# A change to a kernel

A Trainium2 kernel in Tile. Each change is traced through the code before it is run; then its result is given, and at the end why.

## The inputs

From the reference program:

~~~python
D_MODEL = 1024
BATCH = 1
SEQ = 1024
DEPTH = 2
HEAD_DIM = 64
ROT_DIM = HEAD_DIM // 4
ROPE_THETA = 500000.0
A_HEADS = (D_MODEL // 2) // (2 * HEAD_DIM)
B_HEADS = (D_MODEL // 2) // HEAD_DIM
KV_LORA = D_MODEL // 4
IDX_HEADS = 4
IDX_DIM = 64
TOPK_MAX = 256
QBLOCK = 128
C_WIDTH = D_MODEL // 2
CONV_W = 3
POOL_WINDOWS = (2, 4, 8, 16)
POOL_WIDTH = D_MODEL // 2
POOL_GROUP = POOL_WIDTH // len(POOL_WINDOWS)
MEM_LEN = 256
X_HEADS = 4
X_HEAD_DIM = D_MODEL // 8
D_FF = 4 * D_MODEL
EPS = 1e-6
N_EVEN = (DEPTH + 1) // 2
N_ODD = DEPTH // 2
EVEN_SPLITS = (A_HEADS * 2 * HEAD_DIM, A_HEADS * 2 * HEAD_DIM, A_HEADS * 2 * HEAD_DIM,
               B_HEADS * HEAD_DIM, KV_LORA, IDX_HEADS * IDX_DIM, IDX_DIM, IDX_HEADS)
EVEN_IN = sum(EVEN_SPLITS)
ODD_SPLITS = (C_WIDTH, C_WIDTH, C_WIDTH, POOL_WIDTH)
ODD_IN = sum(ODD_SPLITS)
kernel_name = 'hybrid_diff_dsa_conv_pool_trunk'
~~~

The reference program's inputs, by name, type and shape:

~~~text
x: float32 [1, 1024, 1024]
mem: float32 [1, 256, 1024]
positions: int32 [1, 1024]
g_mix: float32 [2, 1024]
g_xattn: float32 [2, 1024]
g_mem: float32 [2, 1024]
g_mlp: float32 [2, 1024]
wq_x: float32 [2, 1024, 512]
wkv_x: float32 [2, 1024, 1024]
gq_x: float32 [2, 128]
gk_x: float32 [2, 128]
wo_x: float32 [2, 512, 1024]
w_up: float32 [2, 1024, 4096]
w_down: float32 [2, 4096, 1024]
w_in_e: float32 [1, 1024, 2628]
gq_a: float32 [1, 64]
gk_a: float32 [1, 64]
lam_q1: float32 [1, 64]
lam_k1: float32 [1, 64]
lam_q2: float32 [1, 64]
lam_k2: float32 [1, 64]
g_sub_a: float32 [1, 128]
g_kv_b: float32 [1, 256]
w_kv_up_b: float32 [1, 256, 1024]
gq_b: float32 [1, 64]
gk_b: float32 [1, 64]
g_kidx: float32 [1, 64]
w_out_e: float32 [1, 1024, 1024]
w_in_o: float32 [1, 1024, 2048]
conv_w: float32 [1, 3, 512]
w_pool: float32 [1, 4, 128, 128]
pool_scale: float32 [1, 512]
w_out_o: float32 [1, 1024, 1024]
~~~

## The kernel

This version passes the check below. Parts that the changes do not touch are left out, as marked.

~~~python
from contextlib import ExitStack
import numpy as np
import concourse.bass as bass
import concourse.tile as tile
from concourse import mybir
from concourse.masks import make_identity
F32 = mybir.dt.float32
F32R = mybir.dt.float32r
BF = mybir.dt.bfloat16
I32 = mybir.dt.int32
AF = mybir.ActivationFunctionType
ALU = mybir.AluOpType
# ... lines 13 to 15 left out
P = 128
D = 1024
S = 1024
NC = D // P
NT = S // P
# ... lines 21 to 25 left out
NF = 16
GP = 4
# ... lines 28 to 44 left out
def body(tc, x, mem, positions, g_mix, g_xattn, g_mem, g_mlp, wq_x, wkv_x, gq_x, gk_x,
# ... lines 46 to 50 left out
    V = nc.vector
# ... lines 52 to 57 left out
    def pool(name, space=None, st=top, bufs=1, **kw):
        if space is not None:
            kw["space"] = space
        return st.enter_context(tc.tile_pool(name=name, bufs=bufs, **kw))
# ... lines 62 to 78 left out
    row = 0
# ... lines 80 to 94 left out
    def split(src, H, L, scale=None, E=None):
        if scale is None:
            act(H, src, AF.Copy)
            (E or V).tensor_sub(L, src, H.bitcast(F32))
        else:
            act(H, src, AF.Copy, scale=scale)
            V.scalar_tensor_tensor(L, src, scale, H.bitcast(F32), op0=ALU.mult, op1=ALU.subtract)
    def zero(o, like):
        V.tensor_scalar(o, like, BIG, 0.0, op0=ALU.is_gt, op1=ALU.mult)
    def mm3(ps, a, b, first, last, more=False):
        (aH, aL), (bH, bL) = a, b
        nc.tensor.matmul(ps, aH, bH, start=first, stop=False, skip_group_check=more)
        nc.tensor.matmul(ps, aH, bL, start=False, stop=False, skip_group_check=more)
        nc.tensor.matmul(ps, aL, bH, start=False, stop=last, skip_group_check=more)
    def newton(o, v, y, t, eps):
        V.scalar_tensor_tensor(t, v, eps, y, op0=ALU.add, op1=ALU.mult)
        V.scalar_tensor_tensor(t, t, -0.5, y, op0=ALU.mult, op1=ALU.mult)
        V.scalar_tensor_tensor(o, t, 1.5, y, op0=ALU.add, op1=ALU.mult)
# ... lines 113 to 118 left out
    xTd = dr.tile([NC, P, S], F32, name="xTd")
    qkvd = dr.tile([S, 8, 3, P], F32, name="qkvd")
    mkvd = dr.tile([2, 2, P, 1024], F32, name="mkvd")
    ud = dr.tile([2, NF, 7, P, 512], F32, name="ud")
    def mk_w(st, n):
        wp = pool("wp", st=st, reuse_waits="tile")
        def wraw(name):
            return wp.tile([P, 1024], F32, name=name, tag="wr", bufs=2)
        def wpair(name):
            return (wp.tile([P, 1024], F32R, name=name + "h", tag="wh", bufs=n),
                    wp.tile([P, 1024], F32R, name=name + "l", tag="wl", bufs=n))
        def wunit(src, a, b, name, E=None, HL=None):
            raw = wraw(name + "r")
            nc.sync.dma_start(raw[:, :a * b].rearrange("p (a b) -> p a b", a=a), src)
            if HL is None:
                HL = wpair(name)
            H, L = HL
            split(raw[:, :a * b], H[:, :a * b], L[:, :a * b], E=E)
            return (H[:, :a * b].rearrange("p (a b) -> p a b", a=a),
                    L[:, :a * b].rearrange("p (a b) -> p a b", a=a))
        return wunit, wraw, wpair
    def kcols(w, c0, n):
        return w.rearrange("(c p) n -> p c n", p=P)[:, :, c0:c0 + n]
# ... lines 142 to 156 left out
    p1 = ExitStack()
    lp = pool("p1", st=p1)
# ... lines 159 to 161 left out
    opp = pool("op1", st=p1)
    psp = pool("ps1", PSUM, st=p1)
    wunit, _, _ = mk_w(p1, 4)
    def mm(name):
        return psp.tile([P, 512], F32, name=name, tag="mm", bufs=8)
    def op(name):
        return opp.tile([P, HW_], F32R, name=name, tag="op", bufs=32)
    def tmp(name, dt=F32):
        return lp.tile([P, 512], dt, name=name, tag="tmp", bufs=4)
# ... lines 171 to 176 left out
    def widx_in(k0, k1):
        widx.append(wunit(kcols(w_in_e[0], 2304, 324)[:, k0:k1, :], k1 - k0, 324, "wi", V))
    pg = mm("pg")
# ... lines 180 to 193 left out
    xg = [[None] * NC for _ in range(2)]
    def prep_x(hf):
        for c in range(NC):
            ps = mm("xtp")
            for i in range(4):
                nc.tensor.transpose(ps[:, i * P:(i + 1) * P], xs[4 * hf + i][:, c * P:(c + 1) * P], ident)
            H, L = op("xgH"), op("xgL")
            split(ps, H, L, gc("g_mix", c))
            xg[hf][c] = (H, L)
            xc = tmp("xc")
# ... lines 204 to 208 left out
            yield 0.9
# ... lines 210 to 216 left out
    def idx_proj(hf, prep):
        ps = [mm("pidx") for _ in range(4)]
        for c in range(NC):
            next(prep)
            H, L = xg[hf][c]
            wH, wL = widx[c // 3]
            for i in range(4):
                sl = slice(i * P, (i + 1) * P)
                mm3(ps[i][:, :324], (H[:, sl], L[:, sl]), (wH[:, c % 3, :], wL[:, c % 3, :]), c == 0, c == NC - 1)
            yield 2.5
# ... lines 227 to 232 left out
    pg = mm("pg")
# ... lines 234 to 237 left out
    def rope(E, v, t0, nt, nh, tag):
# ... lines 239 to 243 left out
        if n > 64:
            ts_ = [tmp("rp")[:, :n] for i in range(4)]
# ... lines 246 to 271 left out
    V.tensor_scalar(nn, nn, MAGIC, None, op0=ALU.add)
    V.tensor_scalar(nn, nn, MAGIC, None, op0=ALU.subtract)
    for cc, src in ((c1, ang), (c2, rr), (c3, rr), (c4, rr)):
        V.scalar_tensor_tensor(rr, nn, -cc, src, op0=ALU.mult, op1=ALU.add)
    V.tensor_scalar(rr, rr, 0.5, None, op0=ALU.mult)
    r2 = lp.tile([P, NT, 8], F32, name="r2", tag="qky", bufs=4)
    V.tensor_mul(r2, rr, rr)
    def horner(o, cs):
        V.tensor_scalar(o, r2, cs[-1], cs[-2], op0=ALU.mult, op1=ALU.add)
        for cc in cs[-3::-1]:
            V.tensor_mul(o, o, r2)
            V.tensor_scalar(o, o, cc, None, op0=ALU.add)
# ... lines 284 to 289 left out
    V.scalar_tensor_tensor(sinT, nn, 2.0, rr, op0=ALU.mult, op1=ALU.mult)
    V.scalar_tensor_tensor(cosT, nn, -2.0, nn, op0=ALU.mult, op1=ALU.mult)
    V.tensor_scalar(cosT, cosT, 1.0, None, op0=ALU.add)
# ... lines 293 to 308 left out
    V.tensor_reduce(le[:, 0:1], l1, axis=AX.X, op=ALU.add)
    V.tensor_reduce(le[:, 1:2], l3, axis=AX.X, op=ALU.add)
    act(le, le, AF.Exp)
    V.tensor_sub(lam, le[:, 0:1], le[:, 1:2])
    V.tensor_scalar(lam, lam, LAM_INIT, -1.0, op0=ALU.add, op1=ALU.mult)
# ... lines 314 to 317 left out
    def idx_fin(hf):
        sl = slice(4 * hf, 4 * hf + 4)
        kiv = idxs[:, sl, 256:320]
        ksq = tmp("ksq")[:, :256].rearrange("p (a b) -> p a b", a=4)
        act(ksq, kiv, AF.Square)
        V.tensor_reduce(ki_ms[:, sl], ksq, axis=AX.X, op=ALU.add)
# ... lines 324 to 329 left out
    def kit(hf):
        ps = mm("kitp")
# ... lines 332 to 354 left out
    COL = {i: k for k, i in enumerate(DV + AC)}
    ND = len(DV)
    kact = sm("kact", [P, NS])
    def topk():
# ... lines 359 to 366 left out
        def q_tr(t):
            qs, qT = qTs[t]
            for j in range(2):
                ps = mm("qitp")
# ... lines 371 to 378 left out
        yield 10.
        kit(1)
        q_tr(2)
        yield 1.
        for t in range(2, NT):
# ... lines 384 to 386 left out
            for k0 in range(0, ext, 512):
# ... lines 388 to 390 left out
                dst = iview(t)[:, k0:k0 + kn]
                for h in range(4):
                    ps = mm("isc")
# ... lines 394 to 396 left out
                    rl = tmp("rl")
                    act(rl[:, :kn], ps[:, k0 - m0:k0 - m0 + kn], AF.Relu)
                    wi = idxs[:, t, 320 + h:321 + h]
                    if h == 0:
                        V.tensor_scalar(dst, rl[:, :kn], wi, None, op0=ALU.mult)
                    else:
                        V.scalar_tensor_tensor(dst, rl[:, :kn], wi, dst, op0=ALU.mult, op1=ALU.add)
# ... lines 404 to 408 left out
                    yield 0.6
# ... lines 410 to 413 left out
        yield 1.
        for i in range(NS):
            c = COL[i]
            V.tensor_scalar(jnk()[:, :EXT[i + 2]], iview(i + 2), 0.0, None, op0=ALU.is_ge, op1=ALU.add,
# ... lines 418 to 420 left out
            yield 1.
        V.tensor_scalar(sgn, cnt, float(TOPK), None, op0=ALU.is_lt)
        V.tensor_mul(krow, sgn, kext)
        V.tensor_scalar(krow, krow, float(TOPK), None, op0=ALU.add)
        V.tensor_scalar(sgn, sgn, -2.0, 1.0, op0=ALU.mult, op1=ALU.add)
        V.scalar_tensor_tensor(kact, krow, -2.0, kact, op0=ALU.mult, op1=ALU.add)
        for i in range(NS):
            c = COL[i]
            E = G if i % 2 else V
            E.tensor_scalar(iview(i + 2), iview(i + 2), sgn[:, c:c + 1], 1.0, op0=ALU.mult, op1=ALU.mult)
            yield 0.6
        for b in range(30, -1, -1):
# ... lines 433 to 438 left out
            for i in DV:
                c = COL[i]
                V.tensor_scalar(jnk()[:, :EXT[i + 2]], iview(i + 2), cf_[:, c:c + 1], None,
                                op0=ALU.is_ge, op1=ALU.add, accum_out=cnt[:, c:c + 1])
            yield 4.2
# ... lines 444 to 447 left out
        for i in AC:
# ... lines 449 to 453 left out
            V.tensor_tensor_reduce(far, far, iview(t), op0=ALU.add, op1=ALU.min, scale=1.0, scalar=BIG,
                                   accum_out=xthr[:, c:c + 1])
            yield 1.5
        V.tensor_copy(xthr[:, :ND], thr[:, :ND])
        V.tensor_mul(xthr, xthr, sgn)
        for i in range(NS):
# ... lines 460 to 463 left out
            E = G if i % 2 else V
            E.tensor_scalar(v, v, sgn[:, c:c + 1], 1.0, op0=ALU.mult, op1=ALU.mult)
            yield 0.6
        for i in range(NS):
# ... lines 468 to 474 left out
            V.tensor_scalar(gt, v, th, None, op0=ALU.is_gt, op1=ALU.add, accum_out=cnt[:, c:c + 1])
            V.tensor_scalar(eq, v, th, None, op0=ALU.is_equal)
            V.tensor_tensor_scan(v, eq, eq, 0.0, op0=ALU.add, op1=ALU.bypass)
            yield 1.5
            V.tensor_scalar(need[:, c:c + 1], cnt[:, c:c + 1], -1.0, float(TOPK), op0=ALU.mult, op1=ALU.add)
            V.scalar_tensor_tensor(eq, v, need[:, c:c + 1], eq, op0=ALU.is_le, op1=ALU.mult)
            V.scalar_tensor_tensor(gt, gt, -1.0, eq, op0=ALU.add, op1=ALU.add)
            yield 1.5
            act(bias[:, EOFF[t]:EOFF[t] + ext], gt, AF.Copy, scale=-NEG)
            yield 0.5
        tap("bias", bias)
    def w_in(c0, name):
        return lambda E: [wunit(kcols(w_in_e[0], c0, 256)[:, 4 * i:4 * i + 4, :], 4, 256, name, E) for i in range(2)]
    def proj(w, name, evac):
        for t in range(NT):
            hf, i = divmod(t, 4)
            sl = slice(i * P, (i + 1) * P)
            ps = mm(name)[:, :256]
            for c in range(NC):
                H, L = xg[hf][c]
                wH, wL = w[c // 4]
                mm3(ps, (H[:, sl], L[:, sl]), (wH[:, c % 4, :], wL[:, c % 4, :]), c == 0, c == NC - 1)
            evac(ps, t)
            yield 2.6
# ... lines 499 to 501 left out
    def qk_block(mmf, g, j, tabs, h0, scl):
        def run(w):
            ms = lp.tile([P, NT, 4], F32, name="msq", tag="msq", bufs=2)
            def evac(ps, t):
                pv = ps.rearrange("p (h e) -> p h e", h=4)
                sq = lp.tile([P, 4, 64], F32, name="sq", tag="sq", bufs=2)
                act(sq, pv, AF.Square, scale=scl[:, t:t + 1])
                y = lp.tile([P, 4, 64], F32, name="qky", tag="qky", bufs=4)
                V.tensor_mul(y, pv, g[:, None, :].to_broadcast([P, 4, 64]))
                V.tensor_reduce(ms[:, t, :], sq, axis=AX.X, op=ALU.add)
                rope(G, y[:, None, :, :], t, 1, 4, "q")
                nc.sync.dma_start(qkvd[t * P:(t + 1) * P, h0 // 2:h0 // 2 + 2, j, :],
                                    y.rearrange("p (a b) e -> p a (b e)", a=2))
            yield from mmf(w, evac)
            rsqrt(mf, ms, my, mt, 1.0 / 64)
            for tab, k in tabs:
                V.scalar_tensor_tensor(tab[:, :, h0:h0 + 4], mf, k, scl[:, :, None].to_broadcast([P, NT, 4]),
                                       op0=ALU.mult, op1=ALU.mult)
        return run
    def v_block(mmf, u0, scl):
        def run(w):
            def evac(ps, t):
                y = lp.tile([P, 256], F32, name="vy", tag="qky", bufs=4)
                act(y, ps, AF.Copy, scale=scl[:, t:t + 1])
                nc.sync.dma_start(qkvd[t * P:(t + 1) * P, u0:u0 + 2, 2, :],
                                    y.rearrange("p (a b) -> p a b", a=2))
            yield from mmf(w, evac)
        return run
# ... lines 530 to 534 left out
    def ck_block(w):
        ckT.extend([(aux(f"ckH{i}", F32R), aux(f"ckL{i}", F32R)) for i in range(2)])
        todo = []
        def ck_tr():
            t, ck = todo.pop(0)
            ps2 = mm("cktp")
            for j in range(2):
                nc.tensor.transpose(ps2[:, j * P:(j + 1) * P], ck[:, j * P:(j + 1) * P], ident)
            for j in range(2):
                split(ps2[:, j * P:(j + 1) * P], ckT[j][0][:, t * P:(t + 1) * P],
# ... lines 545 to 553 left out
        yield from proj(w, "pck", evac)
# ... lines 555 to 559 left out
    def kv_load():
        for j in range(2):
            H, L = aux("kvH", F32R), aux("kvL", F32R)
            wunit(w_kv_up_b[0, j * P:(j + 1) * P, :].rearrange("p (a n) -> p a n", a=1), 1, D, "kv", G, (H, L))
            kvw.append((H, L))
    def kvproj(c0):
        def f(_, evac):
            for t in range(NT):
                sl = slice(t * P, (t + 1) * P)
                ps = mm("pkv")[:, :256]
                for j in range(2):
                    mm3(ps, (ckT[j][0][:, sl], ckT[j][1][:, sl]), tuple(z[:, c0:c0 + 256] for z in kvw[j]),
                        j == 0, j == 1)
                evac(ps, t)
                yield 0.65
# ... lines 575 to 586 left out
    def mem_tr(l):
        mo = mos[l]
        big = [(aux("mH", F32R), aux("mL", F32R)) for _ in range(2)]
        for c in range(0, NC, 2):
            ps = mm("memtp")
# ... lines 592 to 595 left out
            H, L = big[c // 4]
            for d_ in range(2):
                s_ = slice(256 * d_, 256 * d_ + 256)
                o_ = slice(256 * ((c + d_) % 4), 256 * ((c + d_) % 4) + 256)
                split(ps[:, s_], H[:, o_], L[:, o_], gc("g_mem", l * NC + c + d_))
                mo.append((H[:, o_], L[:, o_]))
    def w_mk(l, h):
        return lambda E: wunit(kcols(wkv_x[l], h * P, P), NC, P, "wk", E)
    def w_mv(l, n):
        return lambda E: [wunit(kcols(wkv_x[l], 512 + n * 256, 256)[:, 4 * i:4 * i + 4, :], 4, 256, "wv", E)
# ... lines 606 to 609 left out
    def mk_block(l, h):
        def run(w):
            if h == 0 and l == 0:
                mem_tr(0)
            mo = mos[l]
            ps = mm("mk")[:, :256]
            for c in range(NC):
                mm3(ps, (w[0][:, c, :], w[1][:, c, :]), mo[c], c == 0, c == NC - 1)
            kk = lp.tile([P, 256], F32, name="mkk", tag="qky", bufs=4)
            sq = lp.tile([P, 256], F32, name="mks", tag="qky", bufs=4)
            act(kk, ps, AF.Copy)
            act(sq, ps, AF.Square)
            def tail():
                pm = mm("mkm")[:, :256]
                nc.tensor.matmul(pm, ones_h, sq, start=True, stop=True)
                y = tmp("mky")[:, :256]
                t2 = tmp("mkt")[:, :256]
                rsqrt(sq, pm, y, t2)
                V.scalar_tensor_tensor(kk, kk, gkq[:, l:l + 1], sq, op0=ALU.mult, op1=ALU.mult)
                nc.sync.dma_start(mkvd[l, 0, :, h * 256:(h + 1) * 256], kk)
            while mtail:
                mtail.pop(0)()
            mtail.append(tail)
            yield 2.6
        return run
    def mv_block(l, n):
        def run(w):
            if n == 1 and l == 0:
                mem_tr(1)
            mo = mos[l]
            for i in range(2):
                ps = mm("mv")[:, :256]
                for c in range(NC):
                    H, L = mo[c]
                    sl = slice(i * P, (i + 1) * P)
                    mm3(ps, (H[:, sl], L[:, sl]), (w[c // 4][0][:, c % 4, :], w[c // 4][1][:, c % 4, :]),
                        c == 0, c == NC - 1)
                vv = tmp("mvv")[:, :256]
                while mtail:
                    mtail.pop(0)()
                act(vv, ps, AF.Copy)
                nc.sync.dma_start(mkvd[l, 1, :, i * 512 + n * 256:i * 512 + (n + 1) * 256], vv)
                yield 2.6
        return run
# ... lines 654 to 670 left out
    def all_blocks():
# ... lines 672 to 674 left out
        for b in range(len(blocks)):
            first.append(("b", b))
            for t in range(NT):
                order.append(("b", b))
                if 1 <= b < 5 and t in (1, 3, 6):
                    m = next(mi)
# ... lines 681 to 685 left out
        w, gens = {}, {}
        def ask():
            nonlocal room
            while first and size[first[0]] <= room:
                k = first.pop(0)
# ... lines 691 to 693 left out
        for k in order:
            if k not in gens:
                gens[k] = (blocks if k[0] == "b" else mems)[k[1]][1](w[k])
            v = next(gens[k])
            left[k] -= 1
            if not left[k]:
                drain(gens[k])
# ... lines 701 to 704 left out
            if k == ("b", 8) and left[k] < 4:
                load(lambda: aux("tok0")[:, :768].rearrange("p (t j e) -> p t j e", t=2, j=3))
            if k[0] == "b" and k[1] >= 7:
                weave(iter((v,)), kv, 1.4)
            yield v
    toks = []
    pairs_ = iter([(u, pr) for u in range(8) for pr in range(4)])
    def load(mk):
        u, pr = next(pairs_, (None, None))
        if u is not None:
            tk = mk()
            nc.sync.dma_start(tk.rearrange("p t j e -> p t (j e)"),
                              qkvd[pr * 256:(pr + 1) * 256, u].rearrange("(t p) j e -> p t (j e)", p=P))
            toks.append(tk)
    def all_kv():
        for run in kvs:
            yield from run(None)
# ... lines 722 to 727 left out
    next(ab)
# ... lines 729 to 736 left out
    p1.close()
    class Stage:
        def __init__(self, gain, row, late=False):
            self.gain, self.row, self.late = gain, row, late
            self.xg = [[None] * NC for _ in range(2)]
            self.rb = [None, None]
            self.acc = [None, None]
        def operand(self, hf, c):
            H, L = op("xgH"), op("xgL")
            split(xT[c][:, hs[hf]], H, L, gc(self.gain, self.row * NC + c))
            self.xg[hf][c] = (H, L)
        def chunk(self, hf, c):
            src = xT[c][:, hs[hf]]
            if not (self.late and hf):
# ... lines 751 to 754 left out
            else:
                sq = tmp("sq")
                act(sq, src, AF.Square)
                G.tensor_add(self.acc[hf], self.acc[hf], sq)
        def fin(self, hf):
            if self.rb[hf] is None:
                ps = mm("ms")
                nc.tensor.matmul(ps, ones_d, self.acc[hf], start=True, stop=True)
                rb = here[1].tile([P, HW_], F32, name="rb", tag="rb", bufs=2)
                y, t2 = tmp("rby"), tmp("rbt")
                rsqrt(rb, ps, y, t2)
                self.rb[hf] = rb
            return self.rb[hf]
        def cols(self, hf):
            if self.rb[hf] is None:
                ps = mm("msc")
# ... lines 771 to 773 left out
                rb, rb2, y, t2 = [lp3.tile([P, 4], F32, name=nm, tag=nm, bufs=2) for nm in ("rbc", "rbc2", "qy", "qt")]
                V.tensor_copy(rb2, ps[:, :4])
                rsqrt(rb, rb2, y, t2)
# ... lines 777 to 779 left out
    def out_proj(wsrc, opnd, K, nxt, ncol, E=None):
        per = ncol // P
        ws = {}
        def wl(n):
            g = n // per
            if g not in ws:
                kk = 1024 // ncol
                ws[g] = [wunit(kcols(wsrc, g * ncol, ncol)[:, i * kk:(i + 1) * kk, :], min(K, kk), ncol, "wo", E)
                         for i in range((K + kk - 1) // kk)]
            kk = 1024 // ncol
            return lambda k: tuple(z[:, k % kk, (n % per) * P:(n % per + 1) * P] for z in ws[g][k // kk])
        def half(hf):
            for n in range(NC):
                if NC // per > 4 and hf and n == 0:
                    ws.clear()
                w = wl(n)
                ps = mm("op")
                for k in range(K):
                    mm3(ps, w(k), opnd[hf][k], k == 0, k == K - 1)
                V.tensor_add(xT[n][:, hs[hf]], xT[n][:, hs[hf]], ps)
                nxt.chunk(hf, n)
                yield 0.64 * K
        half.load = wl
        return half
    mixo = [[None] * NC for _ in range(2)]
    s1 = Stage("g_xattn", 0, True)
    wout = out_proj(w_out_e[0], mixo, NC, s1, P)
    p2 = ExitStack()
    up = pool("p2", st=p2, reuse_waits="tile", side="right")
    p2a = ExitStack()
    ua = pool("p2a", st=p2a, reuse_waits="tile")
    psp2 = pool("ps2", PSUM, st=p2, reuse_waits="tile")
    def pm2(name):
        return psp2.tile([P, 512], F32, name=name, tag="mm", bufs=4)
# ... lines 814 to 816 left out
    gsub = up.tile([P, 1], F32, name="gsub")
    eps_1 = up.tile([P, P], F32, name="eps_1")
# ... lines 819 to 821 left out
    def prep(u, E=G):
        U = units[u] = {}
        U["kq"] = [ua.tile([P, 2, S], F32R, name=nm, tag=f"{nm}{u % 2}") for nm in ("kqH", "kqL")]
        U["v"] = up.tile([P, NT, 2, P], F32R, name="v", tag=f"v{u % 2}")
        vH, vL = [U["v"][:, :, i, :] if u < 4 else U["v"][:, :, :, 64 * i:64 * i + 64] for i in range(2)]
        for pr in range(4):
            tk = toks.pop(0)
            load(lambda: ua.tile([P, 2, 3, P], F32, name="tok", tag="tok", bufs=3))
# ... lines 830 to 835 left out
            yield
# ... lines 837 to 840 left out
            split(ps.rearrange("p (j n) -> p j n", j=2), *[z[:, :, 256 * pr:256 * pr + 256] for z in U["kq"]])
            yield
    steps = [(u, t) for u in range(8) for t in (range(NT) if u < 7 else (6, 7, 4, 5, 2, 3, 0, 1))]
    st_ = {}
    def scores(i):
        u, t = steps[i]
        ext = EXT[t]
        T = st_[i] = dict(p=[])
        for nm in ("mx", "nb", "su"):
            T[nm] = up.tile([P, 2], F32, name=nm, tag=nm, bufs=4)
        kq = units[u]["kq"]
        T["p"] = [up.tile([P, 1024], F32, name="p", tag="p", bufs=9) for c in range(2)]
        mx2 = up.tile([P, 2], F32, name="mx2", tag="mx2", bufs=2) if ext > 512 else None
        for k0 in range(0, ext, 512):
# ... lines 855 to 857 left out
            for n, (a, b) in enumerate(((0, 0), (0, 1), (1, 0))):
# ... lines 859 to 864 left out
            for c in range(2):
                V.tensor_tensor_reduce(T["p"][c][:, k0:k0 + kn], ps[:, c, :kn], mask, op0=ALU.add, op1=ALU.max,
# ... lines 867 to 870 left out
    def exps(i):
        u, t = steps[i]
# ... lines 873 to 877 left out
    def norms(i):
        u, t = steps[i]
# ... lines 880 to 882 left out
        if u < 4:
            dg = DG.setdefault((u, t // 2), None) if t % 2 else up.tile([P, 2, P], F32, name="dg", tag="dg", bufs=3)
# ... lines 885 to 891 left out
        else:
            V.reciprocal(ri, ri)
            for c, p_ in enumerate(T["p"]):
# ... lines 895 to 897 left out
    def combine(i):
        u, t = steps[i]
        T, ext = st_[i], EXT[t]
        if u < 4 and t not in COMB:
            p0, p1_ = T["p"]
            V.scalar_tensor_tensor(p0[:, :ext], p1_[:, :ext], T["su"][:, 1:2], p0[:, :ext],
                                   op0=ALU.mult, op1=ALU.add)
    PT = {}
    PB = {4: 12, 2: 4}
    def groups(i):
        u, t = steps[i]
        return [(h, k0) for h in range(1 if u < 4 else 2) for k0 in range(0, t + 1, 4)]
    def transp(i, h, k0):
        u, t = steps[i]
# ... lines 912 to 914 left out
        if key not in PT:
            kp = min(4, 2 * j + 2 - k0)
            PT[key] = tuple(up.tile([P, kp, 256], F32R, name=nm, tag=f"PT{kp}", bufs=PB[kp]) for nm in ("PH", "PL"))
# ... lines 918 to 921 left out
        ps = pm2("ptp")
# ... lines 923 to 926 left out
        split(sv, PT[key][0][:, :kn, qsl], PT[key][1][:, :kn, qsl])
    def values(i):
        u, t = steps[i]
# ... lines 930 to 936 left out
        dst = mix[u][:, j * 256:(j + 1) * 256]
        if isA:
            for k in range(kn):
                pH, pL = PT[(u, j, 0, k // 4 * 4)]
                mm3(po[:, :256], (v[:, k, 0, :], v[:, k, 1, :]), (pH[:, k % 4, :], pL[:, k % 4, :]),
                    k == 0, k == kn - 1)
            act(dst, po[:, :256], AF.Copy)
        else:
            for h in range(2):
                hs_ = slice(256 * h, 256 * h + 256)
                for k in range(kn):
                    for n, z in enumerate(PT[(u, j, h, k // 4 * 4)]):
# ... lines 949 to 951 left out
                act(dst[here, :], po[here, hs_], AF.Copy)
                V.tensor_add(dst[here, :], dst[here, :], po[there, hs_])
        if isA:
            scr = up.tile([P, 3, 256], F32, name="scr", tag="scr", bufs=2)
            sq, y, t2 = scr[:, 0, :], scr[:, 1, :], scr[:, 2, :]
            G.tensor_mul(sq, dst, dst)
            def fin():
                pn = pm2("an")[:, :256]
                nc.tensor.matmul(pn, ones_h, sq, start=True, stop=False)
                dg = DG.pop((u, j))
# ... lines 962 to 965 left out
                V.tensor_mul(t2, pn, y)
                G.tensor_mul(t2, t2, y)
                G.tensor_scalar(t2, t2, -0.5, 1.5, op0=ALU.mult, op1=ALU.add)
                G.tensor_mul(sq, t2, y)
                V.scalar_tensor_tensor(dst, dst, gsub, sq, op0=ALU.mult, op1=ALU.mult)
# ... lines 971 to 975 left out
    NSTEP = len(steps)
    for i in range(NSTEP + 4):
        if i < NSTEP and i % NT == 0:
            u = steps[i][0]
# ... lines 980 to 982 left out
        if i == NSTEP:
            p2a.close()
            wunit, wraw, wpair = mk_w(top, 4)
            wout.load(0)
            wout.load(1)
# ... lines 988 to 995 left out
        if 0 <= i - 3 < NSTEP and steps[i - 3][1] % 2:
# ... lines 997 to 1001 left out
        next(pg_, None)
        if fins and fins[0][0] <= i - 2:
            fins.pop(0)[1]()
        for h, k0 in gs[nh_:]:
            transp(i - 2, h, k0)
    while fins:
        fins.pop(0)[1]()
    for u in range(8):
        tap(f"mix{u}", mix[u][:, :1024])
    p2.close()
# ... lines 1012 to 1017 left out
    def stage_pool(name, ntmp=6):
        if here[0] is not None:
            here[0].close()
        here[0] = ExitStack()
        here[1] = pool(name, st=here[0], reuse_waits="tile")
        here[2] = ntmp
        return here[1]
    stage_pool("mixout")
    def mm(name):
        return psp3.tile([P, 512], F32, name=name, tag="mm", bufs=8)
    def op(name):
        return opp3.tile([P, HW_], F32R, name=name, tag="op", bufs=40)
    def opf(name):
        return opp3.tile([P, HW_], F32, name=name, tag="op", bufs=40)
    def tmp(name, dt=F32):
        return here[1].tile([P, 512], dt, name=name, tag="tmp", bufs=here[2])
    hs = [slice(0, HW_), slice(HW_, S)]
    xT = [xp.tile([P, S], F32, name=f"xT{c}") for c in range(NC)]
    def x_load(hf, c):
        nc.sync.dma_start(xT[c][:, hs[hf]], xTd[c, :, hs[hf]])
    def mix_split(hf, c):
        H, L = op("mxH"), op("mxL")
        split(mix[c][:, hs[hf]], H, L, E=G if c % 2 else V)
        mixo[hf][c] = (H, L)
    for c in range(NC):
        mix_split(0, c)
        x_load(0, c)
        if c == 3:
            wout.load(2)
    for c, _ in enumerate(wout(0)):
# ... lines 1048 to 1050 left out
    for c in range(NC):
        tap(f"xa{c}", xT[c])
    def cross(l, s, nxt):
        stage_pool(f"cross{l}")
        scale = float(P) ** -0.5
        wq = [wunit(kcols(wq_x[l], h * P, P), NC, P, "wq") for h in range(4)]
        mkv = [[(op("mkvH"), op("mkvL")) for _ in range(2)] for _ in range(2)]
        o = [[None] * 4 for _ in range(2)]
        U = [dict() for _ in range(8)]
        def queries(k, c0, c1):
            hf, h = divmod(k, 4)
            u = U[k]
            if c0 == 0:
                u["ps"] = mm("q")
            for c in range(c0, c1):
                mm3(u["ps"], (wq[h][0][:, c, :], wq[h][1][:, c, :]), s.xg[hf][c], c == 0, c == NC - 1)
            if c1 == NC:
                HL = aux("qHL", F32R)
                u["q"] = (HL[:, :512], HL[:, 512:1024])
                split(u["ps"], *u["q"])
                u["sq"] = tmp("qsq")
                act(u["sq"], u["ps"], AF.Square)
        def norm(k):
            hf = k // 4
            u = U[k]
            rb, rb2 = s.cols(hf)
            pn = mm("qn")
            for t in range(4):
                nc.tensor.matmul(pn[:, t:t + 1], u["sq"][:, t * P:(t + 1) * P], ones_h[:, 0:1], start=True, stop=True)
            f, ms, y, t2 = [lp3.tile([P, 4], F32, name=nm, tag=nm, bufs=2) for nm in ("qf", "qm", "qy", "qt")]
            V.tensor_mul(ms, pn[:, :4], rb2)
            rsqrt(f, ms, y, t2)
            V.scalar_tensor_tensor(f, f, scale, rb, op0=ALU.mult, op1=ALU.mult)
            u["f"] = f
        def scores(k):
            hf, h = divmod(k, 4)
            u = U[k]
            mx = lp3.tile([P, 4], F32, name="xmx", tag="xmx", bufs=2)
            su = lp3.tile([P, 4], F32, name="xsu", tag="xsu", bufs=2)
            kk = tuple(z[:, (h % 2) * 256:(h % 2) * 256 + 256] for z in mkv[0][h // 2])
            pss = []
            for tp in range(2):
                ps = mm("xlg")
                for i in range(2):
                    tsl = slice((2 * tp + i) * P, (2 * tp + i + 1) * P)
                    mm3(ps[:, i * 256:(i + 1) * 256], tuple(z[:, tsl] for z in u["q"]), kk, True, True)
                V.tensor_reduce(mx[:, 2 * tp:2 * tp + 2], ps.rearrange("p (t k) -> p t k", t=2), axis=AX.X, op=ALU.max)
                pss.append(ps)
            u["sm"] = mx, su, pss
        def soft(k):
            u = U[k]
# ... lines 1102 to 1116 left out
        def transp(k):
            u = U[k]
            u["PT"] = []
            for j in range(2):
                ps = mm("xtp")
# ... lines 1122 to 1124 left out
                HL = (op("PH"), op("PL"))
                split(ps, *HL)
                u["PT"].append(HL)
        def values(k):
            hf, h = divmod(k, 4)
            ps = mm("xo")
            for j in range(2):
                mm3(ps, tuple(z[:, h * P:(h + 1) * P] for z in mkv[1][j]), U[k]["PT"][j], j == 0, j == 1)
            if hf:
                o[hf][h] = (op("oH"), op("oL"))
            else:
                HL = aux("oHL", F32R)
                o[hf][h] = (HL[:, :512], HL[:, 512:1024])
            split(ps, *o[hf][h])
        wo = out_proj(wo_x[l], o, 4, nxt, 256)
        W = wo(0)
        late = {1: (0,), 2: (1,), 3: (2, 3, 4)}
        for k in range(12):
            if k < 8:
                queries(k, 0, 3)
            else:
                next(W, None)
# ... lines 1147 to 1149 left out
            for c in late.get(k, ()):
# ... lines 1151 to 1153 left out
            if k < 8:
                queries(k, 3, NC)
            else:
                next(W, None)
            if k == 3:
                for c in range(5, NC):
# ... lines 1160 to 1164 left out
            if k in (0, 1):
                raw = wraw("mkvr")
                nc.sync.dma_start(raw, mkvd[l, k])
                for j in range(2):
                    split(raw[:, j * 512:(j + 1) * 512], *mkv[k][j])
        drain(W)
        first = nxt.first_half()
        for _ in wo(1):
            next(first, None)
        drain(first)
    def pairs(ngroup, first, wsrc, nxt, last=None):
        pend = first(0)
        for g in range(ngroup):
            ops = pend
            rows = wsrc[2 * g * P:2 * (g + 1) * P, :].rearrange("(i p) n -> p i n", p=P)
            w = [wunit(rows[:, :, i * HW_:(i + 1) * HW_], 2, HW_, "wd") for i in range(2)]
            pend = first(g + 1) if g + 1 < ngroup else None
            tail = []
            if g == ngroup - 1:
                if last is not None:
                    last()
                todo = [(hf, n0 + n) for n0 in (0, 4) for hf in range(2) for n in range(4)]
            else:
                todo = [(hf, n) for n in range(NC) for hf in range(2)]
            for hf, n in todo:
                ps = mm("dn")
                for k in range(2):
                    mm3(ps, tuple(z[:, k, (n % 4) * P:(n % 4 + 1) * P] for z in w[n // 4]), ops[k][hf], k == 0, k == 1)
                V.tensor_add(xT[n][:, hs[hf]], xT[n][:, hs[hf]], ps)
                if g == ngroup - 1:
                    tail.append((hf, n))
                    if len(tail) > 1:
                        nxt(*tail.pop(0))
# ... lines 1198 to 1208 stand in the diff
                self.acc[hf] = lp3.tile([P, HW_], F32, name="acc", tag="acc", bufs=2)
                act(self.acc[hf], src, AF.Square)
            else:
                sq = tmp("sq")
                act(sq, src, AF.Square)
                G.tensor_add(self.acc[hf], self.acc[hf], sq)
        def rms(self, hf):
            ps = mm("ms")
            nc.tensor.matmul(ps, ones_d, self.acc[hf], start=True, stop=True)
            rb, y, t2 = tmp("rb"), tmp("rby"), tmp("rbt")
            rsqrt(rb, ps, y, t2)
            return rb
# ... lines 1221 to 1226 stand in the diff
            for j, nm in enumerate(("B11", "B21")):
                for i in range(4):
                    z = self.raw[i][j] = opf("hf")
                    self.norm(z, 0, 4 * j + i, rb)
# ... lines 1231 to 1236 stand in the diff
            self.B[nm][i] = (op("hH"), op("hL"))
# ... lines 1238 to 1246 stand in the diff
            yield
            for i in range(4):
                b22[i] = opf("hf")
                self.norm(b22[i], 1, 4 + i, rb)
                V.tensor_sub(t[i], b22[i], t[i])
                self.operand("T2", i, t[i])
                V.tensor_sub(t[i], self.raw[i][1], t[i])
            yield
            for i in range(4):
                self.operand("B22", i, b22[i])
            yield
            for i in range(4):
                V.tensor_sub(b12[i], b22[i], b12[i])
                self.operand("T3", i, b12[i])
            yield
# ... lines 1262 to 1299 stand in the diff
            split(f2, *u2)
            half = lambda u, k: tuple(z[:, k * 512:(k + 1) * 512] for z in u)
            W[p] = dict(S1=h1, S2=half(u1, 0), S4=half(u1, 1), S3=half(u2, 0), A22=half(u2, 1))
        def p1(p):
            X[p] = mm("up")
            prod(X[p], tuple(z[:, :512] for z in A1[p]), "B11", True)
            C[p] = [tmp("c11")]
            act(C[p][0], X[p], AF.Copy)
        def p2(p):
            y = mm("up")
            prod(y, tuple(z[:, 512:] for z in A1.pop(p)), "B21", True)
            c = C[p][0]
# ... lines 1312 to 1317 stand in the diff
            c22 = tmp("c22")
            act(c22, wb, AF.Copy)
            prod(x, w["S2"], "T2", False)
            c12 = tmp("c12")
            act(c12, x, AF.Copy)
# ... lines 1323 to 1328 stand in the diff
            if then is not None:
                p1(then)
            prod(x, w["A22"], "T4", False)
            c21 = tmp("c21")
            act(c21, x, AF.Relu)
# ... lines 1334 to 1374 stand in the diff
        def operands(g, n):
            U[g, n] = []
            for k in range(GP):
                z = tmp("ur")
                nc.sync.dma_start(z, ud[l, g * GP + k, n])
                if n in (0, 5):
                    HL = aux("uHL", F32R)
                    HL = (HL[:, :512], HL[:, 512:])
                else:
                    HL = (op("uH"), op("uL"))
                split(z, *HL)
                U[g, n].append(HL)
        def weights(g, q):
            def raw(z, i, m):
# ... lines 1389 to 1406 stand in the diff
            yield unit(s)
            yield unit(a11)
            G.tensor_sub(s, a12, a11)
            yield unit(s)
            yield unit(a21)
            yield unit(a12)
            yield unit(a22)
        steps = [(g, q, n) for g in range(NG) for q in range(2) for n in range(7)]
        gens, ready = {}, {}
        def prepare(i):
            if i >= len(steps):
                return
# ... lines 1419 to 1459 stand in the diff
    s3 = Stage("g_mix", 1)
    mlp(0, s2, s3.chunk)
    for c in range(NC):
        tap(f"xc{c}", xT[c])
    rec = cp.tile([P, 16], F32, name="rec")
    G.iota(rec, pattern=[[1, 16]], base=1, channel_multiplier=0, allow_small_or_imprecise_dtypes=True)
    V.reciprocal(rec, rec)
    oddp = stage_pool("odd")
    pads = [oddp.tile([P, 1040], F32, name=f"pad{i}") for i in range(3)]
    wpl = wunit(w_pool[0].rearrange("g c d -> c g d"), 4, P, "wpl", None,
                [op("wplH"), op("wplL")])
    def lin_chunk(c0, name, evac):
        w = wunit(kcols(w_in_o[0], c0, P), NC, P, name)
        for hf in range(2):
            ps = mm(name)
            for c in range(NC):
                mm3(ps, (w[0][:, c, :], w[1][:, c, :]), s3.xg[hf][c], c == 0, c == NC - 1)
            evac(hf, ps)
    def conv_chunk(j):
# ... lines 1479 to 1483 left out
        def e2(hf, ps):
            sl = u[:, 16 + hf * 512:528 + hf * 512]
            h_ = tmp("hc")
# ... lines 1487 to 1491 left out
        def e3(hf, ps):
            b = 16 + hf * 512
            g_ = tmp("gb")
            V.tensor_mul(g_, ps, s3.fin(hf))
            cv = tmp("cv")
            act(cv, u[:, b:b + 512], AF.Copy, scale=gc("conv_w", 8 + j))
            V.scalar_tensor_tensor(cv, u[:, b - 1:b + 511], gc("conv_w", 4 + j), cv, op0=ALU.mult, op1=ALU.add)
            V.scalar_tensor_tensor(cv, u[:, b - 2:b + 510], gc("conv_w", j), cv, op0=ALU.mult, op1=ALU.add)
            G.tensor_mul(cv, cv, g_)
            HL = aux("cHL", F32R)
            split(cv, HL[:, :512], HL[:, 512:1024])
            res[hf] = (HL[:, :512], HL[:, 512:1024])
        lin_chunk(j * P, "gb", e3)
        return res
    def pool_chunk(g):
# ... lines 1507 to 1512 left out
        while ptail:
            ptail.pop()()
# ... lines 1515 to 1529 left out
        for hf in range(2):
            HL = aux("pHL", F32R)
            split(cur[:, 16 + hf * 512:528 + hf * 512], HL[:, :512], HL[:, 512:1024])
            pHL.append(HL)
        def tail():
            for hf, HL in enumerate(pHL):
                ps = mm("pool")
                mm3(ps, (wpl[0][:, g, :], wpl[1][:, g, :]), (HL[:, :512], HL[:, 512:1024]), True, True)
                HL2 = aux("dHL", F32R)
                split(ps, HL2[:, :512], HL2[:, 512:1024], gc("pool_scale", g))
                res[hf] = (HL2[:, :512], HL2[:, 512:1024])
        ptail.append(tail)
        return res
    ptail = []
    def odd_first(g):
        r_ = []
        for i in range(2):
            j = (2 * g + i) % 4
            r_.append(conv_chunk(j) if g < 2 else pool_chunk(j))
        return r_
    s4 = Stage("g_xattn", 1, True)
# ... lines 1551 to 1557 stand in the diff
    def finish(hf, c):
        ps = mm("fin")
        for i in range(4):
            nc.tensor.transpose(ps[:, i * P:(i + 1) * P], xT[c][:, hf * 512 + i * P:hf * 512 + (i + 1) * P], ident)
        o_ = tmp("fo")
        act(o_, ps, AF.Copy)
        nc.sync.dma_start(out[0, hf * 512:(hf + 1) * 512, c * P:(c + 1) * P].rearrange("(t p) d -> p t d", p=P),
                          o_.rearrange("p (t d) -> p t d", t=4))
    mlp(1, s5, finish)
    here[0].close()
    top.close()
_INS = ['x', 'mem', 'positions', 'g_mix', 'g_xattn', 'g_mem', 'g_mlp', 'wq_x', 'wkv_x', 'gq_x', 'gk_x',
        'wo_x', 'w_up', 'w_down', 'w_in_e', 'gq_a', 'gk_a', 'lam_q1', 'lam_k1', 'lam_q2', 'lam_k2',
        'g_sub_a', 'g_kv_b', 'w_kv_up_b', 'gq_b', 'gk_b', 'g_kidx', 'w_out_e', 'w_in_o', 'conv_w',
        'w_pool', 'pool_scale', 'w_out_o']
# ... lines 1573 to 1579 stand in the diff
        arrays[f"in_{name}_dram"] = a
        args.append(nc.dram_tensor(f"in_{name}_dram", a.shape, mybir.dt.from_np(a.dtype), kind="ExternalInput").ap())
    args.append(nc.dram_tensor("out_0_dram", (1, S, D), F32, kind="ExternalOutput").ap())
    with tile.TileContext(nc, schedule_with_timeline_sim=True) as tc:
        body(tc, *args)
    r = _run(nc, [arrays], core_ids=[0])
    return r.results[0]["out_0_dram"]
~~~

## The check

Each version is built for the chip and then run in the instruction-level simulator with its race detector on. The run must end, and the outputs must be finite and agree with the reference within bounds. A version can fail by a data race, a semaphore race, a deadlock, NaN or inf, wrong values, a read of memory that it has not written, or a refusal by the build. The simulator fills memory that was never written with NaN and refuses most reads of bytes that still belong to an earlier tile. Tile gives a tile its slot at its first write; tiles of one tag take their slots in the order in which the code first writes them, while other ready work may be reordered; a deadlock over slots is found when the kernel is built. The race detector takes semaphore waits and drains, with what follows from them, as order. Queue order serves between TensorE's matmuls and transposes, except in the row-tile case below; on another engine it does not order a compute instruction's write after an earlier compute instruction's read, whatever the distance. It also counts as data races, when nothing orders them, two engines on one PSUM bank and 32-partition quadrant, reads included; two matmuls from different row tiles of one tiling mode into one bank and quadrant; and two Pool instructions in which different Q7 cores both read or both write the same 16 partitions, the cores being counted from each operand's start partition. A wait on an engine's compute instruction covers its earlier compute instructions. Most reads of SBUF or PSUM bytes last written under another tensor's name are refused, padding included.

## Change 1, to the kernel above

~~~diff
--- before.py
+++ after.py
@@ -1198,11 +1198,12 @@
             while tail:
                 nxt(*tail.pop(0))
     class Halves:
-        def __init__(self, gain, row):
-            self.gain, self.row = gain, row
+        def __init__(self, gain, row, l):
+            self.gain, self.row, self.l = gain, row, l
             self.acc = [None, None]
             self.B = {nm: [None] * 4 for nm in ("B11", "B21", "B22", "T1", "T2", "T3", "T4")}
             self.raw = [[None, None] for _ in range(4)]
+            self.A1 = {}
         def chunk(self, hf, c):
             src = xT[c][:, hs[hf]]
             if c == 0:
@@ -1221,6 +1222,12 @@
         def norm(self, o, hf, c, rb):
             V.scalar_tensor_tensor(o, xT[c][:, hs[hf]], gc(self.gain, self.row * NC + c), rb, op0=ALU.mult,
                                    op1=ALU.mult)
+        def load(self, dst, f):
+            nc.sync.dma_start(dst.rearrange("p (a b) -> p a b", a=NC), kcols(w_up[self.l], f * P, P))
+        def early(self, p, raw):
+            self.load(raw, 2 * p)
+            self.A1[p] = wpair("wu")
+            split(raw, *self.A1[p])
         def first_half(self):
             rb = self.rms(0)
             yield
@@ -1231,6 +1238,8 @@
                     HL = aux("hHL", F32R)
                     self.B[nm][i] = (HL[:, :512], HL[:, 512:])
                     split(z, *self.B[nm][i])
+                    if i == 3:
+                        self.early(j, wraw("wur"))
                     if i % 2:
                         yield
         def operand(self, nm, i, z):
@@ -1238,9 +1247,10 @@
             split(z, *self.B[nm][i])
         def second_half(self):
             rb = self.rms(1)
+            yield
             b12, b22, t = [None] * 4, [None] * 4, [None] * 4
             for i in range(4):
-                b12[i], t[i] = opf("hf"), tmp("ht")
+                b12[i], t[i] = opf("hf"), opf("ht")
                 self.norm(b12[i], 1, i, rb)
                 V.tensor_sub(t[i], b12[i], self.raw[i][0])
                 self.operand("T1", i, t[i])
@@ -1262,38 +1272,28 @@
             for i in range(4):
                 self.operand("T4", i, t[i])
             yield
-    def up_half(l, s):
-        pu = stage_pool(f"up{l}", 12)
-        B = s.B
+    def up_half(l, s, wx, down):
+        B, A1 = s.B, s.A1
+        W = {}
+        X, C = {}, {}
         def prod(ps, w, nm, first):
             for i in range(4):
                 mm3(ps, tuple(z[:, i * P:(i + 1) * P] for z in w), B[nm][i], first and i == 0, i == 3, not first)
-        def load(dst, f):
-            nc.sync.dma_start(dst.rearrange("p (a b) -> p a b", a=NC), kcols(w_up[l], f * P, P))
         def square(z, src):
             V.scalar_tensor_tensor(z, src, 0.0, src, op0=ALU.max, op1=ALU.mult)
-        A1 = {}
-        W = {}
-        X, C = {}, {}
-        def early(p):
-            raw = pu.tile([P, 1024], F32, name="wur", tag="wr1", bufs=1)
-            load(raw, 2 * p)
-            HL = wpair("wu")
-            split(raw, *HL)
-            A1[p] = HL
         def late(p):
             f1, f2 = wraw("wur"), wraw("wur")
-            load(f2, 2 * p + 1)
-            load(f1, 2 * p)
+            s.load(f2, 2 * p + 1)
+            s.load(f1, 2 * p)
             a11, a12 = f1[:, :512], f1[:, 512:]
             a21, a22 = f2[:, :512], f2[:, 512:]
             s1 = tmp("s1")
             G.tensor_add(s1, a21, a22)
+            h1 = tuple(z[:, :512] for z in wpair("wu"))
+            split(s1, *h1)
             G.tensor_sub(a21, a11, a21)
             G.tensor_sub(a11, s1, a11)
             G.tensor_sub(a12, a12, a11)
-            h1 = (tmp("s1h", F32R), tmp("s1l", F32R))
-            split(s1, *h1)
             u1 = wpair("wu")
             split(f1, *u1)
             u2 = wpair("wu")
@@ -1312,6 +1312,8 @@
             V.tensor_add(c, c, y)
             square(c, c)
         def rest(p, then):
+            def store(n, z):
+                nc.sync.dma_start(ud[l, p, n], z)
             w, x, c11 = W.pop(p), X.pop(p), C[p][0]
             wb = mm("up")
             prod(wb, w["S1"], "T1", True)
@@ -1323,6 +1325,10 @@
             prod(wb, w["S4"], "B22", False)
             V.tensor_add(c12, c12, wb)
             square(c12, c12)
+            store(0, c12)
+            t1 = tmp("t1")
+            V.tensor_sub(t1, c11, c12)
+            store(1, t1)
             prod(x, w["S3"], "T3", False)
             V.tensor_add(c22, c22, x)
             square(c22, c22)
@@ -1334,41 +1340,43 @@
             act(c21, c21, AF.Square)
             if then is not None:
                 p2(then)
-            t1, t2, t4 = tmp("t1"), tmp("t2"), tmp("t4")
-            V.tensor_sub(t1, c11, c12)
+            t2, t4 = tmp("t2"), tmp("t4")
             V.tensor_sub(t2, c21, t1)
+            store(2, t2)
+            store(3, c21)
             V.tensor_sub(c11, c21, c11)
+            store(4, c11)
             V.tensor_sub(t4, c22, t2)
-            for n, z in enumerate((c12, t1, t2, c21, c11, c22, t4)):
-                nc.sync.dma_start(ud[l, p, n], z)
-        K0, K1 = 4, 2
+            store(5, c22)
+            store(6, t4)
+        K0, K1 = 4, 1
         sec = s.second_half()
-        early(0)
-        early(1)
-        for p in range(K0):
-            p1(p)
-            if p:
-                p2(p - 1)
-            if p + 2 < K0:
-                early(p + 2)
-            if p == 0:
-                next(sec)
-            if p == 1:
-                late(0)
-            if p == 2:
-                next(sec)
-        p2(K0 - 1)
+        s.early(2, wx("wur"))
+        p1(0)
+        next(sec)
+        s.early(3, wx("wur"))
+        p1(1)
+        p2(0)
+        next(sec)
+        late(0)
+        p1(2)
+        p2(1)
+        next(sec)
+        p1(3)
+        p2(2)
+        p2(3)
         drain(sec)
         for p in range(NF):
             q = p + K1
-            if q >= K0 and q < NF:
-                early(q)
+            if p + 2 >= K0 and p + 2 < NF:
+                s.early(p + 2, wx("wur"))
+            if p == NF - 1:
+                down(0)
             rest(p, q if K0 <= q < NF else None)
             if p + 1 < NF:
                 late(p + 1)
     ORDER = (("A11", 0), ("S1", 1), ("S2", 2), ("S4", 3), ("S3", 4), ("A12", 5), ("A22", 6))
-    def down_half(l, nxt):
-        pd = stage_pool(f"down{l}", 8)
+    def down_half(l, nxt, wx):
         wv = w_down[l].rearrange("(k i p) n -> p i k n", i=2, p=P)
         NG = NF // GP
         U = {}
@@ -1389,18 +1397,16 @@
                 c0 = m * 512 + q * 256
                 nc.sync.dma_start(z.rearrange("p (k n) -> p k n", k=GP), wv[:, i, g * GP:(g + 1) * GP, c0:c0 + 256])
                 return z
-            def own(name):
-                return pd.tile([P, 1024], F32, name=name, tag=name, bufs=1)
             def unit(z):
                 u = wpair("wd")
                 split(z, *u)
                 return u
-            a11 = raw(own("wdr0"), 0, 0)
+            a11 = raw(wx("wdr"), 0, 0)
             yield unit(a11)
             a21 = raw(wraw("wdr"), 0, 1)
             a22 = raw(wraw("wdr"), 1, 1)
-            a12 = raw(own("wdr1"), 1, 0)
-            s = own("wdr2")
+            a12 = raw(wx("wdr"), 1, 0)
+            s = wx("wdr")
             G.tensor_add(s, a21, a22)
             G.tensor_sub(a21, a11, a21)
             G.tensor_sub(a11, s, a11)
@@ -1419,41 +1425,47 @@
             g, q, n = steps[i]
             if n == 0:
                 gens[g, q] = weights(g, q)
+            ready[i] = next(gens[g, q])
             if q == 0:
                 operands(g, n)
-            ready[i] = next(gens[g, q])
         def add(m, hf, ps):
             V.tensor_add(xT[m][:, hs[hf]], xT[m][:, hs[hf]], ps)
+        def run():
+            bank = {}
+            for i, (g, q, n) in enumerate(steps):
+                if i:
+                    prepare(i + AHEAD)
+                w = ready.pop(i)
+                for j in range(2):
+                    b = (0, 1, 0, 1, 0, 2, 0)[n]
+                    new = n in (0, 1, 5)
+                    if new:
+                        bank[j, b] = mm("dn")
+                    ps = bank[j, b]
+                    for k in range(GP):
+                        mm3(ps, tuple(z[:, k * 256 + j * P:k * 256 + j * P + P] for z in w), U[g, n][k],
+                            new and k == 0, k == GP - 1, not new)
+                for j in range(2):
+                    m = 2 * q + j
+                    ps = bank[j, (0, 1, 0, 1, 0, 2, 0)[n]]
+                    add(*((m, 1), (m + 4, 0), (m, 0), (m, 0), (m + 4, 0), (m, 1), (m + 4, 1))[n], ps)
+                if g == NG - 1:
+                    done = {4: ((0, 0), (0, 4)), 6: ((1, 0), (1, 4))}.get(n, ())
+                    for hf, m in done:
+                        for j in range(2):
+                            nxt(hf, m + 2 * q + j)
         AHEAD = 3
-        for i in range(AHEAD):
+        return prepare, run
+    def mlp(l, s, nxt):
+        pw = stage_pool(f"mlp{l}", 10)
+        def wx(name):
+            return pw.tile([P, 1024], F32, name=name, tag="wx", bufs=3)
+        prepare, run = down_half(l, nxt, wx)
+        up_half(l, s, wx, prepare)
+        for i in range(1, 4):
             prepare(i)
-        bank = {}
-        for i, (g, q, n) in enumerate(steps):
-            prepare(i + AHEAD)
-            w = ready.pop(i)
-            for j in range(2):
-                m = 2 * q + j
-                b = (0, 1, 0, 1, 0, 2, 0)[n]
-                new = n in (0, 1, 5)
-                if new:
-                    bank[j, b] = mm("dn")
-                ps = bank[j, b]
-                for k in range(GP):
-                    mm3(ps, tuple(z[:, k * 256 + j * P:k * 256 + j * P + P] for z in w), U[g, n][k],
-                        new and k == 0, k == GP - 1, not new)
-            for j in range(2):
-                m = 2 * q + j
-                ps = bank[j, (0, 1, 0, 1, 0, 2, 0)[n]]
-                add(*((m, 1), (m + 4, 0), (m, 0), (m, 0), (m + 4, 0), (m, 1), (m + 4, 1))[n], ps)
-            if g == NG - 1:
-                done = {4: ((0, 0), (0, 4)), 6: ((1, 0), (1, 4))}.get(n, ())
-                for hf, m in done:
-                    for j in range(2):
-                        nxt(hf, m + 2 * q + j)
-    def mlp(l, s, nxt):
-        up_half(l, s)
-        down_half(l, nxt)
-    s2 = Halves("g_mlp", 0)
+        run()
+    s2 = Halves("g_mlp", 0, 0)
     cross(0, s1, s2)
     for c in range(NC):
         tap(f"xb{c}", xT[c])
@@ -1551,7 +1563,7 @@
     pairs(4, odd_first, w_out_o[0], s4.chunk, lambda: ptail.pop()())
     for c in range(NC):
         tap(f"xd{c}", xT[c])
-    s5 = Halves("g_mlp", 1)
+    s5 = Halves("g_mlp", 1, 1)
     cross(1, s4, s5)
     for c in range(NC):
         tap(f"xe{c}", xT[c])
@@ -1573,7 +1585,7 @@
 def kernel(**inputs):
     import concourse.bacc as _bacc
     from concourse.bass_utils import run_bass_kernel_spmd as _run
-    nc = _bacc.Bacc("TRN2", target_bir_lowering=False, num_devices=1, dynamic_dma_scratch_size=4096)
+    nc = _bacc.Bacc("TRN2", target_bir_lowering=False, num_devices=1, dynamic_dma_scratch_size=1024)
     arrays, args = {}, []
     for name in _INS:
         a = np.ascontiguousarray(inputs[name])
~~~

### Trace

1. The diff, hunk by hunk.
- `Halves.__init__` takes `l` and gains `A1`.
- `load` and `early` become methods. `early` writes a passed raw tile, then a `wpair` (tags `wh`/`wl`, 4 slots each).
- `first_half` calls `early(j, wraw("wur"))` at `i == 3`, during `cross`.
- `second_half` gains a `yield`. `t[i]` moves from `tmp("ht")` (tag `tmp`) to `opf("ht")` (tag `op`).
- `up_half` loses its own stage pool. `late` puts `h1` in a `wpair` instead of two `tmp`.
- `rest` spreads the stores of its seven results out instead of issuing them all together at the end, and `t1` is formed earlier.
- The prologue is unrolled, `K1` goes from 2 to 1, and `down(0)` is called at the last `p`.
- `down_half` takes `wx` tiles in place of `own`. It returns `prepare, run`, and `prepare` now asks for weights before operands.
- `mlp` opens one pool with `tmp` 10 and `wx` 3. The `Halves(...)` calls change and the DMA scratch becomes 1024.

2. `early` inside `cross`. Is there a weight slot for it? `wo` has ncol 256, so `per` = 2, K = 4, and there are four units, which fill all 4 `wh`/`wl` slots. `ws.clear()` needs `NC // per > 4`, and 4 is not. In `wo(1)`, unit 0 is last used at n=1 and unit 1 at n=3. The generator `first` advances once per n:
- n=0 runs `rms`.
- n=1 runs j=0, i=0 and 1.
- n=2 runs i=2 and 3, then `early(0)`.
- n=4 runs `early(1)`.
Each request follows the last traced read of the unit whose slot it takes, and nothing that frees the slot depends on the new pair. This place holds. `kcols(w_up[self.l], f * P, P)` has the same shape as the removed `load`, and `wraw`, of width 1024, is written by the DMA before `split` reads it.

3. `t[i]` in tag `op`. The pool function reads `opp3.tile([P, HW_], F32, name=name, tag="op", bufs=40)`, and `op` uses the same tag and the same 40 slots. Do the tiles that must live together number at most 40? First, the permanent ones: `operand` does `self.B[nm][i] = (op("hH"), op("hL"))` for T1, T2, B22, T3 and T4, four i each. That is 5 × 4 × 2 = 40 tiles. B11 and B21 sit in `aux` and do not count.

How long do these 40 live? `rest(p)` does `prod(wb, w["S1"], "T1", True)`, then S2 with T2, S4 with B22, S3 with T3 and A22 with T4. It runs for every p from 0 to 15, so none of the 40 is released before `rest(15)`.

4. The slot count through `second_half`, giving each tile its earliest release:
- Start: `raw` holds 8.
- First loop: each i adds `b12`, `t` and two T1 tiles and drops `raw[i][0]`. At the end there are raw1 4, b12 4, t 4, T1 8 = 20.
- Second loop: `b22` adds 4 and T2 adds 8. `V.tensor_sub(t[i], self.raw[i][1], t[i])` is the last read of raw1, so 4 go. Now b12 4, t 4, b22 4, T1 8, T2 8 = 28.
- B22 adds 8: 36.
- T3: `V.tensor_sub(b12[i], b22[i], b12[i])` ends b22[i], the operand adds 2, and the split ends b12[i]. Each trip is −1 +2 −1, the peak is 37 and the end is 36: 32 operand tiles plus four `t`.
- T4, `self.operand("T4", i, t[i])`: i=0 goes 36 → 38 → 37. i=1 goes 39 → 38. i=2 goes 40 → 39.
- i=3 starts with 39 live: 38 operand tiles and `t[3]`. H takes slot 40. L then needs slot 41.

5. Can anything free a slot before L is written? `split` without a scale is `act(H, src, AF.Copy)` and then `(E or V).tensor_sub(L, src, H.bitcast(F32))`. The first write of L, where its slot is given, itself reads `src` = `t[3]`, so `t[3]` cannot be released first. H is read by the same instruction. The other 38 tiles have readers in `rest(15)`. `rest(0)` already needs T4 in `prod(x, w["A22"], "T4", False)`, whose i=3 trip reads this L, and so does every `rest` call after it; each keeps its `u2` weight pair, in tags of 4 slots, until that product, so `rest(15)` cannot be reached without this L. So L waits for a slot, the slot waits for `rest(15)` or for the write of L, and `rest` waits for L. The cycle has no exit, and reordering other work does not help, because the 40 final tiles plus `t[3]` must coexist in any order.

In the code before the change `t` was in tag `tmp`, so T4 ended at exactly 40 of 40. That agrees with the constant 40 and shows no spare slot was left. The hunk moving `t` to `opf` breaks this.

6. Weight slots in `up_half`. A1[0] to A1[3] fill all four. `late(0)` takes A1[0]'s slot after `p2(0)`, then those of A1[1] and A1[2], freed by `p2(1)` and `p2(2)`. These are traced later, but they need B21, A1 and what `p1` makes, and not W[0], so they can run. In the steady loop at p=3, W[3] holds 3 and A1[4] one. `early(5)` waits for S1's pair, which is freed by the first `prod` of `rest(3)`. No second cycle shows here.

7. Stores and `tmp`. `store(0, c12)` follows `square(c12, c12)`, and `t1` reads c11 and c12 as the old line did. `store(3, c21)` comes after its Square. `V.tensor_sub(c11, c21, c11)` follows the formation of t1. The values agree with the old tuple order c12, t1, t2, c21, c11, c22, t4. In `rest(0)` four c11 tiles and six others make 10, within the new count.

8. `down(0)` at p=15. `operands(0, 0)` reads `ud` for units 0 to 3, stored long before and tracked by Tile, and takes `aux`, whose slot count is in lines left out. Space: `mlp` needs 3·4096 + 10·2048 = 32768 bytes per partition, against 28672 in each old stage. The scratch argument falls by 3072. The total cannot be formed from the printed lines.

9. Weighing. The slot cycle of steps 4 and 5 is certain on every schedule and would be met while the build allocates slots in the first `mlp`. A refusal for space is only possible. The forecast is a deadlock over tag `op`, found when the kernel is built.

Verdict before the run: it deadlocks (chance of passing: 4 in 100).

### Result

The version deadlocked.

~~~text
DeadlockException: Deadlock detected!
Tile wur_12809 (needed by I-12810, InstDMACopy from kernel.py::1226) is waiting for a slot of tag 'wx' of pool 'mlp0' (bufs=3); all of that tag's slots are held by wur_12410, wur_12523, wur_12666.
Tile wur_12390 (needed by I-12391, InstDMACopy from kernel.py::1226) is waiting for a slot of tag 'wr' of pool 'wp' (bufs=2); all of that tag's slots are held by wur_12282, wur_12283.
Tile hL_12193 (needed by I-12195, InstTensorTensor from kernel.py::98) is waiting for a slot of tag 'op' of pool 'op3' (bufs=40); all of that tag's slots are held by hH_11988, hH_11996, hH_12004, hH_12012, hH_12070, hH_12078, hH_12086, hH_12094, hH_12144, hH_12148, hH_12152, hH_12156, hH_12161, hH_12166, hH_12171, hH_12176, hH_12180, hH_12184, hH_12188, hH_12192, hL_11989, hL_11997, hL_12005, hL_12013, hL_12071, hL_12079, hL_12087, hL_12095, hL_12145, hL_12149, hL_12153, hL_12157, hL_12162, hL_12167, hL_12172, hL_12177, hL_12181, hL_12185, hL_12189, ht_12009.
If the tiles on a line above must be live at the same time, raise bufs= for their tag or give some of them another tag.
  line 1595, in kernel: with tile.TileContext(nc, schedule_with_timeline_sim=True) as tc:
~~~

## Trying a fix

Steps 3 to 5 of the trace found this fault. `hL_12193` is the low half of `T4`, i=3; the 40 holders of `op` are 20 `hH`, 19 `hL` and `ht_12009`. The `wx` and `wr` lines wait downstream. A repair must keep `t` outside tag `op`.

~~~diff
--- before.py
+++ after.py
@@ -1251,5 +1251,5 @@
             b12, b22, t = [None] * 4, [None] * 4, [None] * 4
             for i in range(4):
-                b12[i], t[i] = opf("hf"), opf("ht")
+                b12[i], t[i] = opf("hf"), tmp("ht")
                 self.norm(b12[i], 1, i, rb)
                 V.tensor_sub(t[i], b12[i], self.raw[i][0])
~~~

With `t` in `tmp`, the T4 loop ends at 40 of 40 `op` slots. In `tmp`, four `c11`, four `ht` and `c22`, `c12` make 10; `t1` then waits for an `ht`, which T4 releases without needing `rest`. The earlier `rb`, `rby`, `rbt` and `s1` also fit. The patch adds no bytes. What remains open is the change's own space total of 32768 bytes against 28672, and any race that the deadlock hid. Chance of passing: 77 in 100.

The patched version passed the check.

The run confirms that the slot cycle is gone and that the change's pools fit the build; the patched version was not run on a chip. The patch cures the fault by undoing one line, so `t` again takes four of the ten `tmp` slots. "A repair must keep `t` outside tag `op`" is too strong: moving only `t[3]` would bring T4 to 40, and a 41st `op` slot, untested for space, would admit the last L.

## Why change 1 failed

A tile's slot must be free at its first write, so a source that this write reads still counts. The rule comes from the check's statement that a tile gets its slot at its first write, together with the code's `bufs=40`. Before the change `tmp("ht")` kept the sources in another tag, and the lasting operand tiles alone filled `op`.

On a chip. The build stops while the instructions are being ordered, so no program exists and nothing reaches a chip.

The trace in hindsight. Steps 3 to 5 decided it and hold: 40 lasting operand tiles plus `t[3]` in a tag of 40.

Step 6, "No second cycle shows here", is borne out by the patched version, which keeps those lines and passes. The `wx` and `wr` waits went with the `op` cycle. Step 8 left the `aux` slots and the space total open because the lines are left out; the patched version passes with both as they stand after the change.

To carry over. When a temporary moves into a tag whose slots are all needed by lasting tiles, count the live tiles at each allocation up to the last, including a source that the tile's first write still reads.
